# A change to a kernel

A Trainium2 kernel in Tile. Each change is traced through the code before it is run; then its result is given, and at the end why.

## The inputs

From the reference program:

~~~python
D_MODEL = 1024
BATCH = 1
SEQ = 512
DEPTH = 2
GRID_W = 64
CTX_LEN = 256
N_MIXERS = 2
N_ATTN_LAYERS = (DEPTH + 1) // 2
N_SSD_LAYERS = DEPTH // 2
EPS = 1e-6
HEAD_DIM = 64
N_HEADS = D_MODEL // HEAD_DIM
N_KV_HEADS = N_HEADS // 4
GQA_GROUP = N_HEADS // N_KV_HEADS
Q_DIM = N_HEADS * HEAD_DIM
KV_DIM = N_KV_HEADS * HEAD_DIM
QKV_DIM = Q_DIM + 2 * KV_DIM
Q_BLOCK = 128
ROPE_THETA = 10000.0
ROPE_AXIS_DIM = HEAD_DIM // 2
D_INNER = 2 * D_MODEL
SSM_HEAD_DIM = 64
N_SSM_HEADS = D_INNER // SSM_HEAD_DIM
N_SSM_GROUPS = 8
HEADS_PER_GROUP = N_SSM_HEADS // N_SSM_GROUPS
D_STATE = 128
D_CONV = 5
CHUNK = 128
GN = N_SSM_GROUPS * D_STATE
CONV_DIM = D_INNER + 2 * GN
SSD_IN_DIM = D_INNER + CONV_DIM + 2 * N_SSM_HEADS
D_FF = 2816
FFN_CONV = 3
kernel_name = "hybrid_gqa_ssd_prefix_dit_block"
~~~

The reference program's inputs, by name, type and shape:

~~~text
x: float32 [1, 512, 1024]
c: float32 [1, 1024]
ctx: float32 [1, 256, 1024]
c_ctx: float32 [1024]
ada_w: float32 [2, 1024, 6144]
ada_b: float32 [2, 6144]
norm_mix_w: float32 [2, 1024]
norm_ffn_w: float32 [2, 1024]
attn_w_qkv: float32 [1, 1024, 1536]
attn_q_norm: float32 [1, 64]
attn_k_norm: float32 [1, 64]
attn_w_o: float32 [1, 1024, 1024]
ssd_w_in: float32 [1, 1024, 6208]
ssd_conv_w: float32 [1, 5, 4096]
ssd_conv_b: float32 [1, 4096]
ssd_dt_bias_f: float32 [1, 8, 4]
ssd_dt_bias_b: float32 [1, 8, 4]
ssd_a_log_f: float32 [1, 8, 4]
ssd_a_log_b: float32 [1, 8, 4]
ssd_d: float32 [1, 8, 4]
ssd_norm_w: float32 [1, 2048]
ssd_w_out: float32 [1, 2048, 1024]
ffn_w_up: float32 [2, 1024, 5632]
ffn_conv_w: float32 [2, 3, 2816]
ffn_conv_b: float32 [2, 2816]
ffn_w_down: float32 [2, 2816, 1024]
~~~

## The kernel

This version passes the check below. Parts that the changes do not touch are left out, as marked.

~~~python
from contextlib import ExitStack
import numpy as np
import concourse.bass as bass
from concourse import mybir
P = 128
F32 = mybir.dt.float32
F32R = mybir.dt.float32r
AF = mybir.ActivationFunctionType
ALU = mybir.AluOpType
AX = mybir.AxisListType
PSUM = bass.MemoryType.PSUM
D = 1024
KT = D // P
L = 512
C = 256
T = L + C
HD = 64
NH = 16
NKV = 4
FF = 2816
NFT = FF // P
EPS = 1e-6
PC = {}
_n = 0
def _col(name, n):
    global _n
    PC[name] = _n
    _n += n
# ... lines 29 to 45 left out
NPAR = _n
CST_IDENT, CST_BLK, CST_SEL, CST_COS, CST_SIN = 0, 128, 130, 132, 132 + L
NCST = 132 + 2 * L
class Ctx:
    pass
def t3(g, name, dt=F32, n=T):
    return g.t3p.tile([P, n], dt, tag="t3", bufs=g.n3, name=name)
def t4(g, name, dt=F32):
    return g.p.tile([P, 1024], dt, tag="t4", bufs=10, name=name)
def _r(ap):
    return ap.bitcast(F32)
def split(g, src, hi, lo, lo_engine="dve", pin=False):
    nc = g.nc
    keep = g.tc.keep_in_program_order if pin else lambda i: i
    keep(nc.scalar.copy(hi, src))
    eng = nc.vector if lo_engine == "dve" else nc.gpsimd
    keep(eng.tensor_tensor(lo, src, _r(hi), ALU.subtract))
def load_w(g, dram, lo_engine="dve", pin=False):
    st = t4(g, "wst")
    wh = t4(g, "wh", F32R)
    wl = t4(g, "wl", F32R)
    g.nc.sync.dma_start(st, dram)
    split(g, st, wh, wl, lo_engine=lo_engine, pin=pin)
    return wh, wl
def mm3(g, w, outs, first, last):
    wh, wl = w
    mm = g.nc.tensor.matmul
    for out, (ah, al) in outs:
        mm(out, wh, ah, start=first, stop=False)
        mm(out, wh, al, start=False, stop=False)
    for out, (ah, al) in outs:
        mm(out, wl, ah, start=False, stop=last)
def ada(g, src, layer, chunks, m0, nm, big=True):
# ... lines 79 to 81 left out
    st = []
# ... lines 83 to 89 left out
    ps = Bank(g, "ps_ada")
# ... lines 91 to 95 left out
    tr = g.t3p.tile([P, 512], F32, tag="t2", bufs=6, name="ada_tr")[:, 0:n]
# ... lines 97 to 102 left out
def modulation(g, ps, layer, ch, m0, nm, nv=2):
    nc = g.nc
    c0 = PC[f"adab{layer}"] + ch * KT + m0
    md = g.mod[layer][ch][:, m0 : m0 + nm, :nv]
    nc.vector.tensor_tensor(md, ps, g.par[:, c0 : c0 + nm].unsqueeze(2).broadcast_to([P, nm, nv]), ALU.add)
    if ch in (1, 4):
        n0 = PC[("nmix" if ch == 1 else "nffn") + str(layer)] + m0
        nc.vector.scalar_tensor_tensor(g.moda[layer][ch][:, m0 : m0 + nm, :nv], md, 1.0,
                                       g.par[:, n0 : n0 + nm].unsqueeze(2).broadcast_to([P, nm, nv]),
                                       ALU.add, ALU.mult)
def ada_dve(g):
    nc = g.nc
    cb = g.t3p.tile([P, 2 * D], F32, name="cb")
    nc.sync.dma_start(cb, g.I["cflat"].broadcast_to([P, 2 * D]))
    follow(g, nc.scalar.activation(cb, cb, AF.Silu))
    for layer, ch, nv in [(0, 5, 2)] + [(1, ch, 2 if ch < 2 else 1) for ch in range(6)]:
        md = g.mod[layer][ch]
        for m in range(KT):
            w = g.t3p.tile([P, D], F32, tag="wada", bufs=3, name="wada")
            nc.sync.dma_start(w, g.I["adaT"][(ch + 1 if layer else 0) * KT + m])
            for v in range(nv):
                junk = g.t3p.tile([P, D], F32, tag="junk", bufs=1, name="junk")
# ... lines 125 to 128 left out
BREAK = object()
class Fill:
    def __init__(self):
        self.q, self.cool, self.left = [], {}, 0.0
    def add(self, gen):
        self.q.append(gen)
    def run(self, us):
        self.left = min(self.left, 0.0) + us
        self.cool = {g: n - 1 for g, n in self.cool.items() if n > 1}
        for g in list(self.q):
            while self.left > 0 and g not in self.cool:
                r = next(g, None)
                if r is None:
                    self.q.remove(g)
                    break
                if r is BREAK:
                    self.cool[g] = 3
                    self.left -= 1.0
                else:
                    self.left -= r
    def require(self, gen):
        for _ in gen:
            pass
        if gen in self.q:
            self.q.remove(gen)
    def drain(self):
        for g in self.q:
            for _ in g:
                pass
        self.q = []
def follow(g, bi):
    if g.last_act is not None:
        g.tc.add_manual_dep(bi.ins, g.last_act.ins.name, mybir.DependencyInfo(
            mybir.DependencyClass.NoSync, mybir.DependencyReason.DATA), reason="order of tables")
    g.last_act = bi
def ln_exp(g):
    follow(g, g.nc.scalar.preload_act_table_set("natural_log_exp_and_others"))
def rstd_rows(g, sq, n, cols, width, name, bank):
# ... lines 167 to 169 left out
    ps = bank(f"ss{name}")
    for t in range(nt):
        nc.tensor.matmul(ps[:, t * c : (t + 1) * c], sq[:, t * P : (t + 1) * P], cols, start=True, stop=True)
    small = lambda nm: g.p.tile([P, nt * c], F32, tag="rst", bufs=8, name=nm)
# ... lines 174 to 178 left out
    nc.vector.scalar_tensor_tensor(u, y, -0.5, u, ALU.mult, ALU.mult)
    rb = t3(g, f"rb{name}", n=n)
    wide = lambda v: v.unsqueeze(2).broadcast_to([P, nt * c, P // c])
    nc.vector.scalar_tensor_tensor(rb.rearrange("p (a b) -> p a b", b=P // c), wide(u), 1.5, wide(y), ALU.add, ALU.mult)
    yield BREAK
    out = []
    for t0 in range(0, nt, 4):
# ... lines 186 to 189 left out
def parts(x, a=0, b=1 << 30):
    x = x if isinstance(x, list) else [x]
    out, c = [], 0
    for ap in x:
        n = ap.shape[-1]
        lo, hi = max(a, c), min(b, c + n)
        if lo < hi:
            out.append((ap[:, lo - c : hi - c], lo - a, hi - a))
        c += n
    return out
def htiles(g, n, name):
    return tuple(g.p.tile([P, n], F32R, tag=f"h{n}", bufs=16, name=f"{p}{name}") for p in ("hh", "hl"))
def modulated(g, hl, x, rs, a, b, layer, ca, cb, v, m, pool=False):
    nc = g.nc
    n = b - a
    t = t3(g, "ht", n=n)
    for ap, c0, c1 in parts(x[m], a, b):
        nc.vector.scalar_tensor_tensor(t[:, c0:c1], ap, g.moda[layer][ca][:, m, v : v + 1], rs[:, c0:c1],
                                       ALU.mult, ALU.mult)
    bias = g.mod[layer][cb][:, m, v : v + 1]
    hi, lo = (h[:, a:b] for h in hl)
    if pool:
        nc.scalar.activation(t, t, AF.Identity, bias=bias)
        nc.scalar.copy(hi, t)
        nc.gpsimd.tensor_tensor(lo, t, _r(hi), ALU.subtract)
        return
    nc.scalar.activation(hi, t, AF.Identity, bias=bias)
    nc.vector.scalar_tensor_tensor(lo, t, bias, _r(hi), ALU.add, ALU.subtract)
SEGS = {1: [(1, 0, C)], 0: [(0, 0, L // 2), (0, L // 2, L)]}
def ending(streams):
    return [s for i in reversed(range(len(streams))) for s in SEGS[i]]
def S(g, name):
    return g.ps.tile([P, 1024], F32, tag="S", bufs=2, name=name)
def Bank(g, name):
    return g.ps.tile([P, 512], F32, tag="B", bufs=4, name=name)
class Norm:
    def __init__(self, g, layer, ca, cb, streams, name):
        self.g, self.a, self.name, self.streams = g, (layer, ca, cb), name, streams
        self.h = [[htiles(g, n, f"{name}{i}_{m}") for m in range(KT)] for i, (n, v) in enumerate(streams)]
        self.acc = {}
    def sq(self, seg, x, m):
        i, a, b = seg
        nc = self.g.nc
        sq = t3(self.g, f"sq{self.name}", n=b - a)
        for ap, c0, c1 in parts(x[i][m], a, b):
            nc.scalar.activation(sq[:, c0:c1], ap, AF.Square)
        if m in (0, 6):
            self.acc[seg, m] = sq
            return
        acc = self.acc[seg, 6 if m == 7 else 0]
        (nc.vector if m == 7 else nc.gpsimd).tensor_tensor(acc, acc, sq, ALU.add)
        if m == 7:
            nc.vector.tensor_tensor(acc, acc, self.acc[seg, 0], ALU.add)
    def gen(self, seg, x, lag=2):
        i, a, b = seg
        g, nc, n = self.g, self.g.nc, b - a
        for _ in range(lag):
# ... lines 247 to 249 left out
        for _ in range(lag):
            yield
        rs = t3(g, f"rs{self.name}", n=n)
        nc.scalar.copy(rs, next(rows)[0][:, :n])
        for m in range(KT):
            modulated(g, self.h[i][m], x[i], rs, a, b, *self.a, self.streams[i][1], m,
                      pool=m in ((1, 4) if a else (1, 3, 5, 7)))
            yield
def gemm_in(g, tiles, h, off, segs):
    for run in segs:
        for ps, w in tiles:
            for k in range(KT):
                ks = slice(k * P, (k + 1) * P)
                mm3(g, (w[0][:, ks], w[1][:, ks]),
                    [(ps[:, off[i] + a : off[i] + b], tuple(t[:, a:b] for t in h[i][k])) for i, a, b in run],
                    k == 0, k == KT - 1)
                yield
def firsts(g, *units):
    return [load_w(g, u) for u in units]
def first_tiles(g, ws, norm, bg):
    ends = ending(norm.streams)
    tiles = [(S(g, "ps_first"), w) for w in ws]
    for _ in gemm_in(g, tiles, norm.h, (0, L), [[s] for s in ends]):
        next(bg, None)
    for _ in bg:
        pass
    return [ps for ps, _ in tiles]
def attention(g, fill, X, late):
    nc, I = g.nc, g.I
    S64 = slice(0, 64), slice(64, 128)
    Bk, Sb = (lambda name: Bank(g, name)), (lambda name: S(g, name))
    t2 = lambda name, dt=F32: g.t3p.tile([P, 512], dt, tag="t2", bufs=6, name=name)
    g.h = [[htiles(g, n, f"a{i}_{m}") for m in range(KT)] for i, n in enumerate((L, C))]
    hl, hc = g.h
    kn = g.par[:, PC["kn"] : PC["kn"] + 1]
    ET = mybir.EngineType
# ... lines 286 to 291 left out
    def slab_tile(name):
        if not spare:
            return t3(g, name, F32R)
        tag, bufs, n = spare.pop(0)
        return g.t3p.tile([P, n], F32R, tag=tag, bufs=bufs, name=name)[:, :W6]
    def slab():
        k = len(slabs)
        slabs.append(None)
        st = t4(g, "wst")[:, :W6]
        nc.sync.dma_start(st, I["wslab"][k])
        yield
        slabs[k] = hi, lo = slab_tile("wsh"), slab_tile("wsl")
        split(g, st, hi, lo, lo_engine="pool" if k < 7 else "dve")
    loads = [slab() for _ in range(KT)]
    xs = [[X[:, m, c0:c1] for m in range(KT)] for c0, c1 in ((0, L), (L, T))]
    next(mods[0])
    next(loads[0])
    nc.sync.dma_start(g.cst, I["cst"][:, :CST_COS])
    for m in range(1, 5):
        next(mods[m])
        next(loads[m])
        if m == 2:
            for a in range(0, KT, 4):
                nc.sync.dma_start(X[:, a : a + 4, L:], I["ctxT"][a * P : (a + 4) * P].rearrange("(k p) t -> p k t", p=P))
    warm = Bk("warm")
    def warmth(n):
        for _ in range(n):
            nc.tensor.matmul(warm[:, :P], g.ones, g.ones, start=True, stop=True)
    warmth(38)
    acc = t3(g, "acc", n=L)
    for m in range(KT):
        sq = t2("sql") if m else acc
        nc.scalar.activation(sq, xs[0][m], AF.Square)
        if m:
            nc.vector.tensor_tensor(acc, acc, sq, ALU.add)
    norm = rstd_rows(g, acc, L, g.ones[:, :1], D, "a", Bk)
    g.qn8 = g.const.tile([P, 1], F32, name="qn8")
    nc.vector.tensor_scalar(g.qn8, g.par[:, PC["qn"] : PC["qn"] + 1], HD ** -0.5, None, ALU.mult)
    e = g.p.tile([P, 2 * KT], F32, name="silu")
# ... lines 331 to 338 left out
    rsl, _, _ = next(norm)
    next(mods[0])
    next(loads[0], None)
    modulated(g, hl[0], xs[0], rsl, 0, L, 0, 1, 0, 0, 0)
    rs_ps, rsl = rsl, t3(g, "rsl", n=L)
    nc.scalar.copy(rsl, rs_ps)
    pl = [Sb("ps_l") for _ in range(2)]
    pl = [pl[j // 2][:, (j % 2) * 512 : (j % 2) * 512 + 512] for j in range(4)] + [Bk("ps_l"), Bk("ps_l")]
    def k_step(m, j, out, h):
        ks = slice(j * P, (j + 1) * P)
        mm3(g, tuple(w[:, ks] for w in slabs[m]), [(out, h[m])], m == 0, m == KT - 1)
    for m in range(KT):
        if 1 <= m < KT - 5 + 1:
            next(mods[m + 5 - 1])
            next(loads[m + 5 - 1])
        if m == 1:
            sqc = t3(g, "sqc", n=C)
        if m in (1, 2):
            for a in range(4 * m - 4, 4 * m):
# ... lines 358 to 361 left out
        if m == 3:
            norm = rstd_rows(g, sqc, C, g.ones[:, :1], D, "a", Bk)
            next(norm)
        if m == 4:
            rsc = t3(g, "rsc", n=C)
            pt, _, _ = next(norm)
            nc.scalar.copy(rsc, pt[:, :C])
        for j in range(6):
            if m + 1 < KT and j == 0:
                next(mods[m + 1])
            k_step(m, j, pl[j], hl)
            if m + 1 < KT:
                if j == 0:
                    next(loads[m + 1], None)
                if j == 0 + 1:
                    next(mods[m + 1])
                    modulated(g, hl[m + 1], xs[0], rsl, 0, L, 0, 1, 0, 0, m + 1)
            if m >= 4 and j == 1:
                for a in (2 * m - 8, 2 * m - 7):
                    modulated(g, hc[a], xs[1], rsc, 0, C, 0, 1, 0, 1, a, pool=True)
    for _ in mods:
        next(_, None)
    man.__exit__(None, None, None)
    nc.sync.dma_start(g.cs, I["cst"][:, CST_COS:])
    raw = [t3(g, f"raw{j}") for j in range(6)]
    for j in range(6):
        nc.scalar.copy(raw[j][:, :L], pl[j])
    wv = []
    vt = [g.t3p.tile([P, NKV * HD], F32, name=f"v{t}") for t in range(T // P)]
    def values():
        for t in range(T // P):
            h, c0 = (hl, t * P) if t < 4 else (hc, t * P - L)
            ps = Bk("ps_v")
            for k in range(KT):
                w = tuple(w[:, (k % 4) * 256 : (k % 4 + 1) * 256] for w in wv[k // 4])
                ah, al = (a[:, c0 : c0 + P] for a in h[k])
                for i, (s, mv) in enumerate(((ah, w[0]), (ah, w[1]), (al, w[0]))):
                    nc.tensor.matmul(ps[:, :256], s, mv, start=k == 0 and i == 0, stop=k == KT - 1 and i == 2)
                yield 0.32
            nc.scalar.copy(vt[t], ps[:, :256])
    def normed(qs, gain, eng):
        sq = t3(g, "qsq")
        nc.scalar.activation(sq, qs, AF.Square)
        nc.scalar.activation(qs, qs, AF.Identity, scale=gain)
        sw = t2("qsw")
        for b in range(4):
            nc.sync.dma_start(sw[32 * (b ^ 1) : 32 * (b ^ 1) + 32], qs[32 * b : 32 * b + 32, :L])
        eng.tensor_tensor(qs[:, :L], qs[:, :L], g.cos, ALU.mult)
        eng.tensor_tensor(sw, sw, g.sin, ALU.mult)
        eng.tensor_tensor(qs[:, :L], qs[:, :L], sw, ALU.add)
        for r in rstd_rows(g, sq, T, g.blk, HD, "q", Bk):
            if r is not BREAK:
                pt, c0, c1 = r
                nc.vector.tensor_tensor(qs[:, c0:c1], qs[:, c0:c1], pt[:, : c1 - c0], ALU.mult)
            yield BREAK
    k2 = {}
    def keys(j, qs, eng):
        yield from normed(qs, kn, eng)
        nat = t3(g, f"kh{j}", F32R), t3(g, f"kl{j}", F32R)
        swp = t3(g, f"khs{j}", F32R), t3(g, f"kls{j}", F32R)
        split(g, qs, *nat)
        for a, b in zip(swp, nat):
            for e in range(2):
                nc.sync.dma_start(_r(a)[S64[e]], _r(b)[S64[1 - e]])
        k2[2 * j], k2[2 * j + 1] = (nat, swp), (swp, nat)
        yield 0
    qprep = {}
    def queries(p, qs, eng):
        if qs is None:
            w = load_w(g, I["wq"][p - 4], lo_engine="pool")
            yield BREAK
            qs = t3(g, "qs")
            for h, c0, n in ((hc, L, C), (hl, 0, L)):
                ps = Bk("ps_q")
                for k in range(KT):
                    ks = slice(k * P, (k + 1) * P)
                    mm3(g, (w[0][:, ks], w[1][:, ks]), [(ps[:, :n], h[k])], k == 0, k == KT - 1)
                    yield 3 * n / 2400
                nc.scalar.copy(qs[:, c0 : c0 + n], ps[:, :n])
            yield BREAK
        yield from normed(qs, g.qn8, eng)
        qprep[p] = t3(g, "qh", F32R), t3(g, "ql", F32R)
        split(g, qs, *qprep[p])
        yield 0
    onesr = g.const.tile([P, P], F32R, name="onesr")
    nc.scalar.copy(onesr, g.ones)
    id2 = g.const.tile([P, HD], F32, name="id2")
    for h in S64:
        nc.gpsimd.tensor_copy(id2[h], g.ident[h, h])
    small = lambda name, dt=F32: g.p.tile([P, 2, T // P], dt, tag="mx", bufs=4, name=name)
    class Pair:
        def __init__(self, p):
            self.p, self.kv = p, p // 2
            self.todo = []
        def maxima(self):
            qh, kh = qprep[self.p][0], [h for h, _ in k2[self.kv]]
            lat, ctx, mz = small("ma"), small("mb"), small("mz")
            def scores(ts, k0, n, out):
                ps = Sb("ps_m")
                for i, t in enumerate(ts):
                    for e in range(2):
                        nc.tensor.matmul(ps[:, 512 * e + n * i : 512 * e + n * i + n], qh[S64[e], t * P : (t + 1) * P],
                                         kh[e][S64[e], k0 : k0 + n], start=True, stop=True)
                nc.vector.reduce_max(out[:, :, ts[0] : ts[-1] + 1], ps.rearrange("p (e t k) -> p e t k", e=2, k=n),
                                     axis=AX.X, negate=True)
            scores((4, 5), L, C, lat)
            nc.vector.tensor_copy(ctx[:, :, 4:], lat[:, :, 4:])
            yield
            for t in (0, 2):
                scores((t,), 0, L, lat)
                yield
                scores((t + 1,), 0, L, lat)
                yield
                scores((t, t + 1), L, C, ctx)
                if t:
                    for e in range(2):
                        for h in range(2):
                            nc.vector.tensor_tensor(mz.rearrange("p h t -> p t h")[S64[e], :, h], lat[S64[h], e],
                                                    ctx[S64[h], e], ALU.min)
                    self.diag = g.t3p.tile([P, T], F32R, tag="mrow", bufs=2, name=f"diag{self.p}")
                    v = self.diag.rearrange("p (t h q) -> p t h q", h=2, q=64)
                    for h in range(2):
                        nc.vector.tensor_tensor(v[:, :, h], id2.unsqueeze(1).broadcast_to([P, T // P, 64]),
                                                mz[:, h].unsqueeze(2).broadcast_to([P, T // P, 64]), ALU.mult)
                yield
        def steps(self):
            (qh, ql), kk = qprep[self.p], k2[self.kv]
            po = acc = None
            o = g.t3p.tile([P, T], F32, tag="o", bufs=2, name=f"o{self.p}")
            def values(po, pr, t, off, n, first, last):
                v = vt[t][:, self.kv * HD : (self.kv + 1) * HD]
                for e in range(2):
                    nc.tensor.matmul(po[S64[e], :n], v, pr[:, 512 * e + off : 512 * e + off + n], start=first, stop=last)
            def final(po, ps, acc, out):
                n = out.shape[-1]
                for e in range(2):
                    nc.tensor.matmul(ps[S64[e], :n], g.ones[:, :HD], acc[:, n * e : n * e + n], start=True, stop=True)
                y, u = t2("y")[:, :n], t2("u")[:, :n]
                nc.scalar.activation(y, ps, AF.Ln)
                nc.scalar.activation(y, y, AF.Exp, scale=-1.0)
                nc.vector.tensor_tensor(out, po, y, ALU.mult)
                nc.vector.scalar_tensor_tensor(u, ps, -1.0, y, ALU.mult, ALU.mult)
                nc.vector.scalar_tensor_tensor(out, u, 2.0, out, ALU.add, ALU.mult)
            def later_lat(po, pr, t, acc):
                values(po, pr, t, 0, L, t == 0, t == 5)
                if t == 5:
                    final(po, Bk("ps_sum"), acc, o[:, :L])
            def later_ctx(pr, acc):
                pc = Bk("ps_oc")
                for t in range(2):
                    values(pc, pr, 4 + t, C * t, C, t == 0, t == 1)
                final(pc[:, :C], pc[:, C:], acc, o[:, L:])
                if self.p < 6:
                    nc.sync.dma_start(odram[self.p], o)
            prev = None
            for t in range(7):
                ps, pr = Sb("ps_s"), g.t3p.tile([P, 1024], F32, tag="pr", bufs=3, name="pr")
                for q0, n, k0, off in (((0, L, t * P, 0),) if t < 6 else ((L, C, L, 0), (L, C, L + P, C))):
                    q, k = slice(q0, q0 + n), slice(k0, k0 + P)
                    outs = [ps[:, 512 * e + off : 512 * e + off + n] for e in range(2)]
                    for i, (a, b) in enumerate(((0, qh), (1, qh), (0, ql))):
                        for e in range(2):
                            nc.tensor.matmul(outs[e], kk[e][a][S64[e], k], b[S64[e], q], start=i == 0, stop=False)
                    for e in range(2):
                        nc.tensor.matmul(outs[e], onesr[S64[e]], self.diag[S64[e], q], start=False, stop=True)
                nc.scalar.activation(pr, ps, AF.Exp)
                if t == 0:
                    po = Bk("ps_o")
                elif t == 1:
                    acc = g.t3p.tile([P, 1024], F32, tag="acc", bufs=1, name="acc")
                    nc.vector.tensor_tensor(acc, prev, pr, ALU.add)
                elif t < 6:
                    nc.vector.tensor_tensor(acc, acc, pr, ALU.add)
                else:
                    acc = t2("accc")
                    halves = pr.rearrange("p (e k q) -> p e k q", e=2, k=2)
                    nc.vector.tensor_tensor(acc.rearrange("p (e q) -> p e q", e=2), halves[:, :, 0], halves[:, :, 1], ALU.add)
                prev = pr
                yield (lambda t=t, pr=pr, po=po, acc=acc: later_lat(po, pr, t, acc)) if t < 6 else (
                    lambda pr=pr, acc=acc: later_ctx(pr, acc))
            g.o.append(o)
    early = [keys(0, raw[0], nc.vector), queries(0, raw[1], nc.vector)]
    for n, j in enumerate((0, 1, 2, 4, 5, 3)):
        ps = Bk("ps_c")
        for k in range(KT):
            k_step(k, j, ps[:, :C], hc)
        nc.scalar.copy(raw[j][:, L:], ps[:, :C])
        if n in (1, 3):
            wv.append(load_w(g, I["wv"][len(wv)], pin=True))
        for i in {1: "k", 2: "q", 3: "kk", 4: "qqk", 5: "q"}.get(n, ""):
            next(early[i == "q"])
    vals = values()
    for gen in early:
        for _ in gen:
            next(vals)
            next(vals)
    qgen = {p: queries(p, raw[{1: 2, 2: 4, 3: 5}[p]] if p < 4 else None, nc.gpsimd) for p in range(1, 8)}
    kgen = keys(1, raw[3], nc.gpsimd)
    g.oT = []
    odram = [g.dp.tile([P, T], F32, name=f"odram{p}") for p in range(6)]
    def osplit(p):
        hl_, hc_ = htiles(g, L, f"ol{p}"), htiles(g, C, f"oc{p}")
        o = g.o[p]
        if p < 6:
            o = t3(g, f"od{p}")
            nc.sync.dma_start(o, odram[p])
        split(g, o[:, :L], *hl_)
        split(g, o[:, L:T], *hc_)
        g.oT.append((hl_, hc_))
    adas = list(fill.q)
    fill.q = [kgen if o == "k" else adas.pop(0) if o == "a" else qgen[int(o)] for o in "123a4k5a6a7aaa"]
    g.o = []
    pairs = [Pair(p) for p in range(NH // 2)]
    m = pairs[0].maxima()
    for i, _ in enumerate(vals):
        if i % 5 == 2:
            next(m, None)
        if i % 6 == 5:
            next(qgen[1], None)
    for _ in m:
        pass
    late_step = None
    for p in range(NH // 2):
        m = iter(())
        if p < 7:
            fill.require(qgen[p + 1])
            if p == 3:
                fill.require(kgen)
            m = pairs[p + 1].maxima()
        us = 1.75 if p < 6 else 2.9
        for t, todo in enumerate(pairs[p].steps()):
            next(m, None)
            if late_step:
                late_step()
            late_step = todo
            if t == 0:
                if p == 6:
                    for i in range(5):
                        osplit(i)
                    late()
            if p == 7 and t == 3:
                osplit(5)
                osplit(6)
            fill.run(us)
    late_step()
    osplit(7)
def down(g, ws, acts, gate, streams, x, order, norm=None, ms=range(KT), side=iter(())):
    nc = g.nc
    bg = iter(())
    for group in order:
        for m in ms:
            cols = slice(m * P, (m + 1) * P)
            ps = [(i, a, b, Bank(g, f"ps_d{i}")[:, : b - a]) for i, a, b in group]
            for i, a, b, o in ps:
                for k, (wh, wl) in enumerate(ws):
                    mm3(g, (wh[:, cols], wl[:, cols]), [(o, tuple(t[:, a:b] for t in acts[k][i]))],
                        k == 0, k == len(ws) - 1)
            for i, a, b, o in ps:
                for ap, c0, c1 in parts(x[i][m], a, b):
                    v = streams[i][1]
                    nc.vector.scalar_tensor_tensor(ap, o[:, c0:c1], gate[:, m, v : v + 1], ap, ALU.mult, ALU.add)
                if norm:
                    norm.sq((i, a, b), x, m)
            next(bg, None)
            next(side, None)
        if norm:
            for _ in bg:
                pass
            bg = norm.gen(group[0], x, 2)
    return bg
def ffn(g, layer, streams, x, h, first, nxt=None, side=iter(()), after=()):
    nc, I = g.nc, g.I
    ns = len(streams)
    tot = sum(n for n, _ in streams)
    off = [0, L]
    cw = [g.par[:, PC[f"fw{layer}{t}"] : PC[f"fw{layer}{t}"] + NFT] for t in range(3)]
    cb = g.par[:, PC[f"fb{layer}"] : PC[f"fb{layer}"] + NFT]
    whole = [[(i, 0, n) for i, (n, _) in enumerate(streams)]]
    def gemm(t):
        if t % NFT == 0:
            ps = first[t // NFT]
        else:
            w = load_w(g, I["wup"][layer, t])
            if t % NFT == 1:
                out = []
                for i in range(ns):
                    ps = Bank(g, "ps_up1")
                    for _ in gemm_in(g, [(ps, w)], h, (0, 0), [[s] for s in whole[0] if s[0] == i]):
                        pass
                    out.append((ps, [i]))
                return [(ps[:, : streams[i][0]], off[i], off[i] + streams[i][0], i) for ps, (i,) in out]
            ps = S(g, "ps_up")
            for _ in gemm_in(g, [(ps, w)], h, off, [[s] for s in whole[0]]):
                pass
        return [(ps[:, :tot], 0, tot, None)]
    def up(f):
        pg = gemm(f)
        cv = t3(g, "cv", n=tot)
        w0, w1, w2 = (c[:, f : f + 1] for c in cw)
        for ps, a, b, _ in pg:
# ... lines 662 to 667 left out
        follow(g, nc.scalar.activation(cv, cv, AF.Silu))
        some = (2, 2, 2, 3)[f] if ns > 1 and f < 4 else 1
        for _ in range(some):
            next(side, None)
        pu = gemm(NFT + f)
        for _ in range(some):
            next(side, None)
        hd = t3(g, "hd", n=tot)
        for ps, a, b, _ in pu:
            nc.vector.tensor_tensor(hd[:, a:b], cv[:, a:b], ps, ALU.mult)
        hi, lo = t3(g, "hdh", F32R, n=tot), t3(g, "hdl", F32R, n=tot)
        split(g, hd, hi, lo)
        return [(hi[:, off[i] : off[i] + streams[i][0]], lo[:, off[i] : off[i] + streams[i][0]]) for i in range(ns)]
    gate = g.mod[layer][5]
    segs, f = [], 0
    for n in [3] + [2] * 8 + [3] if nxt else [2] * 11:
        segs.append(range(f, f + n))
        f += n
    acts, pend, wf = {}, None, []
    def flush(fs, order, norm=None, after=None):
        ws = [load_w(g, I["wdown"][layer, f * P : (f + 1) * P]) for f in fs]
        if after:
            wf.extend(firsts(g, *after))
        return down(g, ws, [acts.pop(f) for f in fs], gate, streams, x, order, norm, side=side)
    for fs in segs:
        for j, f in enumerate(fs):
            acts[f] = up(f)
            if j == 0 and pend:
                flush(pend, whole)
        pend = fs
    for _ in side:
        pass
    if nxt:
        ln_exp(g)
    return flush(pend, [[s] for s in ending(streams)], nxt, after), wf
def ssd(g, x, norm, wf, bg, close):
    nc, I, tc = g.nc, g.I, g.tc
# ... lines 705 to 708 left out
    pool = lambda n, **k: ph.enter_context(tc.tile_pool(name=n, bufs=1, **k))
    dp = pool("dram", space=bass.MemoryType.DRAM)
    xd = dp.tile([D, L], F32, name="xd")
    for m in range(KT):
        nc.sync.dma_start(xd[m * P : (m + 1) * P], x[0][m])
    close()
    g.t3p, g.n3 = pool("pt"), 9
    TW = L + 2 + C
    t3 = lambda g, nm, dt=F32: g.t3p.tile([P, TW], dt, tag="t3", bufs=g.n3, name=nm)
    t2 = lambda nm, dt=F32, n=512: g.t3p.tile([P, n], dt, tag="t2", bufs=39, name=nm)
    small = lambda nm, shape: g.t3p.tile(shape, F32, name=nm)
    tok = lambda t: slice(t * P + (2 if t >= 4 else 0), (t + 1) * P + (2 if t >= 4 else 0))
    def gemm(w, streams):
        ps = S(g, "ps_in")
        for _ in gemm_in(g, [(ps, w)], h, (0, L), [[(i, 0, (L, C)[i])] for i in streams]):
            pass
        return ps
    H2 = 64
    ps = ps_dt
# ... lines 728 to 730 left out
    TH = T // 2
    r64 = lambda nm: t3(g, nm)[:, :TH]
    e, u, d0, dt = r64("dte"), r64("dtu"), r64("dtd"), r64("dt")
    for i in range(2):
        hs, src = slice(i * H2, (i + 1) * H2), ps[i * H2 : (i + 1) * H2, i * TH : (i + 1) * TH]
        nc.scalar.activation(e[hs], src, AF.Abs, bias=par("dtb", 0)[hs])
        nc.scalar.activation(dt[hs], src, AF.Relu, bias=par("dtb", 0)[hs])
# ... lines 738 to 752 left out
    for i in range(0, P, H2):
        f, b = slice(i, i + 32), slice(i + 32, i + 64)
        nc.vector.tensor_tensor_scan(acs[f], msk[f], la[f], 0.0, ALU.mult, ALU.add)
        nc.vector.tensor_tensor_scan(acs[b, ::-1], msk[b], la[b, ::-1], 0.0, ALU.mult, ALU.add)
    follow(g, nc.scalar.activation(la, acs, AF.Exp))
    ad, ead = dp.tile([H2, L], F32, name="ad"), dp.tile([H2, L], F32, name="ead")
    for dst, src in ((ad, acs), (ead, la)):
        nc.sync.dma_start(dst[:, :TH], src[:H2])
        nc.sync.dma_start(dst[:, TH:], src[H2:, : L - TH])
    raws = [small(f"raw{i}", [P, TW + 4]) for i in range(2)]
    for r in raws:
        for c0 in (0, L + 2, TW + 2):
            nc.vector.memset(r[:, c0 : c0 + 2], 0.0)
    raw_n = [0]
    late = []
    def conv(ps, j, both, cv):
        raw = raws[raw_n[0] % 2]
        raw_n[0] += 1
        n = TW if both else L
        nc.scalar.copy(raw[:, 2 : 2 + L], ps[:, :L])
        if both:
            nc.scalar.copy(raw[:, L + 4 : L + 4 + C], ps[:, L:T])
        nc.scalar.activation(cv, raw[:, 2 : 2 + n], AF.Identity, scale=par("sw2", j), bias=par("sb", j))
        for tap in (0, 1, 3, 4):
            i = nc.vector.scalar_tensor_tensor(cv, raw[:, tap : tap + n], par(f"sw{tap}", j), cv, ALU.mult, ALU.add)
            while late:
                g.tc.add_manual_dep(i.ins, late.pop().ins.name, mybir.DependencyInfo(
# ... lines 780 to 782 left out
    class Group:
        pass
    def inproj(gi):
        G = Group()
        ld = lambda i: load_w(g, I["win"][6 * gi + i])
        G.x = []
        for j in range(2):
            ps = ps_x0 if gi == j == 0 else gemm(ld(j), (1, 0))
            G.x.append(conv(ps, 2 * gi + j, True, t3(g, "xf")))
            yield G
        for name, i, st in (("B", 2, (1, 0)), ("C", 3, (0,))):
            ps = gemm(ld(i), st)
            yield None
            setattr(G, name, conv(ps, 8 * i + gi, i == 2, t3(g, "Bf") if i == 2 else t2("Cf")))
            yield G
        G.z = []
        for j in range(2):
            ps = gemm(ld(4 + j), (0,))
            z = t2("z")
            follow(g, nc.scalar.activation(z, ps[:, :L], AF.Silu))
            G.z.append(z)
            yield G
    c4 = lambda ap: ap.rearrange("p (c t) -> p c t", t=P)
    gated = []
    acc = [None]
    def core(gi, G):
        xt = g.t3p.tile([P, nt, 256], F32, tag="xt", bufs=1, name="xt")
        for t0, t1 in ((0, 2), (2, 4), (4, nt)):
            pt = Bank(g, "ps_xt")
            for t in range(t0, t1):
                for j in range(2):
                    c0 = (t - t0) * 256 + j * P
                    nc.tensor.transpose(pt[:, c0 : c0 + P], G.x[j][:, tok(t)], g.ident)
            nc.scalar.copy(xt[:, t0:t1].rearrange("p a b -> p (a b)"), pt[:, : (t1 - t0) * 256])
        yield
        Bt = t3(g, "Bt")
        for t0, t1 in ((0, 4), (4, nt)):
            pt = Bank(g, "ps_bt")
            for t in range(t0, t1):
                nc.tensor.transpose(pt[:, (t - t0) * P : (t - t0 + 1) * P], G.B[:, tok(t)], g.ident)
            nc.scalar.copy(Bt[:, t0 * P : t1 * P], pt[:, : (t1 - t0) * P])
        def weighted(d, t0, t1):
            w = t3(g, "xw")[:, : (t1 - t0) * 256].rearrange("p (t r q) -> p t r q", r=4, q=HD)
            h0 = d * 32 + 4 * gi
            nc.vector.tensor_tensor(w, xt[:, t0:t1].rearrange("p t (r q) -> p t r q", q=HD),
                                    dw[:, t0:t1, h0 : h0 + 4].unsqueeze(3).broadcast_to([P, t1 - t0, 4, HD]), ALU.mult)
            return {t: w[:, t - t0].rearrange("p r q -> p (r q)") for t in range(t0, t1)}
        st = []
        def state(i, xw):
            ps = Bank(g, "ps_st")
# ... lines 833 to 838 left out
            if i == 0:
                nc.scalar.copy(hn, ps)
            else:
                nc.gpsimd.tensor_tensor(hn.rearrange("p (d r q) -> p d r q", d=2, r=4),
                                        st[-1].rearrange("p (d r q) -> p d r q", d=2, r=4),
                                        dec[:, i, :, 4 * gi : 4 * gi + 4].unsqueeze(3).broadcast_to([P, 2, 4, HD]),
                                        ALU.mult)
                nc.vector.tensor_tensor(hn, hn, ps, ALU.add)
            st.append(hn)
        xw = [weighted(0, 4, 6), weighted(1, 4, 6)]
        yield
        pc = Bank(g, "ps_cb")
        for c in range(4):
            cs = slice(c * P, (c + 1) * P)
            nc.tensor.matmul(pc[:, cs], G.B[:, cs], G.C[:, cs], start=True, stop=True)
        cb = t2("cb")
        nc.scalar.copy(cb, pc)
        state(0, xw)
        xw = [weighted(0, 0, 3), weighted(1, 1, 4)]
        W = []
        for r in range(4):
            hd = 4 * gi + r
            E = []
            for d in range(2):
                row = d * 32 + hd
                e = t2("E")
                nc.sync.dma_start(e, ad[row : row + 1, :].broadcast_to([P, L]))
                nc.gpsimd.affine_select(c4(e), c4(e), pattern=[[0, 4], [1 - 2 * d, P]], compare_op=ALU.is_ge,
                                        fill=-1e30, base=0, channel_multiplier=2 * d - 1)
                for c in range(4):
                    cs = slice(c * P, (c + 1) * P)
                    follow(g, nc.scalar.activation(e[:, cs], e[:, cs], AF.Exp, bias=nacs[:, c, row : row + 1]))
                    if d == 0:
                        nc.scalar.activation(e[:, cs], e[:, cs], AF.Identity, scale=dtT[:, c, row : row + 1])
                if d:
                    nc.gpsimd.tensor_tensor(c4(e), c4(e), dtT[:, :4, row : row + 1].broadcast_to([P, 4, P]), ALU.mult)
                E.append(e)
            nc.vector.tensor_tensor(E[0], E[0], E[1], ALU.add)
            W.append(E[0])
        yield
        for i in range(1, 4):
# ... lines 880 to 883 left out
        for pr in range(2):
            ec = []
            for d in range(2):
                e = t2("ec")
                for k in range(2):
                    row = d * 32 + 4 * gi + 2 * pr + k
                    nc.sync.dma_start(e[64 * k : 64 * k + 64], ead[row : row + 1, :].broadcast_to([64, L]))
                ec.append(e)
            for d in range(2):
                po = Bank(g, "ps_yo")
                for c in range(4):
                    s = st[3 - c if d else c]
                    c0 = d * 256 + pr * P
                    nc.tensor.matmul(po[:, c * P : (c + 1) * P], s[:, c0 : c0 + P], G.C[:, c * P : (c + 1) * P],
                                     start=True, stop=True)
                late.append(nc.vector.tensor_tensor(ec[d], ec[d], po, ALU.mult))
            nc.gpsimd.tensor_tensor(ec[0], ec[0], ec[1], ALU.add)
            py = Bank(g, "ps_y")
            for c in range(4):
                cs = slice(c * P, (c + 1) * P)
                for e in range(2):
                    r = 2 * pr + e
                    nc.tensor.matmul(py[64 * e : 64 * e + 64, cs], xt[:, c, r * HD : (r + 1) * HD], W[r][:, cs],
                                     start=True, stop=True)
            y = G.x[pr][:, :L]
            late.append(nc.vector.scalar_tensor_tensor(y, y, par("sd", 2 * gi + pr), py, ALU.mult, ALU.add))
            nc.vector.tensor_tensor(y, y, ec[0], ALU.add)
            nc.vector.tensor_tensor(G.z[pr], G.z[pr], y, ALU.mult)
            sq = t2("ysq")
            nc.scalar.activation(sq, G.z[pr], AF.Square)
            if acc[0] is None:
                acc[0] = sq
            else:
                nc.gpsimd.tensor_tensor(acc[0], acc[0], sq, ALU.add)
            gated.append(G.z[pr])
            yield
    prev = iter(())
    for gi in range(8):
        i = -1
        for G in inproj(gi):
            if G is None:
                next(prev, None)
                continue
# ... lines 927 to 964 left out
    xn = [[g.p.tile([P, C], F32, tag="h256", bufs=16, name=f"x{m}{i}") for i in range(2)] for m in range(KT)]
# ... lines 966 to 969 left out
    def ysplit():
        j = len(ys)
        w = par("snw", j)
        hi, lo = htiles(g, L, f"y{j}") if j < 8 else (t2("yh", F32R), t2("yl", F32R))
        nc.scalar.activation(hi, gated[j], AF.Identity, scale=w)
        nc.vector.scalar_tensor_tensor(lo, gated[j], w, _r(hi), ALU.mult, ALU.subtract)
        ys.append((hi, lo))
    gate = g.mod[1][2]
    rs = t2("rsy")
    def add_out(m, ps, a, b):
        t = t2("wot")
        nc.vector.scalar_tensor_tensor(t[:, a:b], ps, gate[:, m, 0:1], rs[:, a:b], ALU.mult, ALU.mult)
        for ap, c0, c1 in parts(xn[m], a, b):
            nc.vector.tensor_tensor(ap, ap, t[:, a + c0 : a + c1], ALU.add)
    po = [S(g, "ps_wo") for _ in range(2)]
    pm = [po[i // 2][:, (i % 2) * 512 : (i % 2) * 512 + L] for i in range(4)]
    def m_tile(m, ws, ps, a, b, ks, bg=iter(())):
        for k in ks:
            c0 = (k % 8) * P
            mm3(g, tuple(w[:, c0 : c0 + P] for w in ws[k // 8]), [(ps, tuple(t[:, a:b] for t in ys[k]))],
                k == 0, k == 15)
            if k % 2:
                next(bg, None)
# ... lines 993 to 1027 left out
        _, a, b = seg
# ... lines 1029 to 1033 left out
        for _ in bg:
# ... lines 1035 to 1039 left out
def body(nc, tc, I, out, dbg=None):
    g = Ctx()
    g.nc, g.tc, g.I = nc, tc, I
    g.last_act, g.tables = None, False
    es = ExitStack()
    pool = lambda n, st=es, **k: st.enter_context(tc.tile_pool(name=n, bufs=1, **k))
    g.const, g.p = pool("const"), pool("p")
    g.ps = g.t3p = None
    phx, pha = ExitStack(), ExitStack()
    X = pool("x", phx).tile([P, KT, T], F32, name="X")
    g.t3p, g.n3 = pool("pa", pha), 18
    g.dp = pool("adram", pha, space=bass.MemoryType.DRAM)
    g.ps = pool("ps", space=PSUM)
    cst = g.cst = g.const.tile([P, CST_COS], F32, name="cst")
    g.cs = g.t3p.tile([P, 2 * L], F32, name="cs")
    g.cos, g.sin = g.cs[:, :L], g.cs[:, L:]
    g.par = g.const.tile([P, NPAR], F32, name="par")
# ... lines 1057 to 1061 left out
    g.ones = g.const.tile([P, P], F32, name="ones")
    nc.vector.memset(g.ones, 1.0)
    g.sc32 = g.const.tile([P, KT, 32], F32, name="sc32")
# ... lines 1065 to 1067 left out
    g.mod = [[g.const.tile([P, KT, 2], F32, name=f"mod{i}{c}") for c in range(6)] for i in range(2)]
    g.moda = [{c: g.const.tile([P, KT, 2], F32, name=f"moda{i}{c}") for c in (1, 4)} for i in range(2)]
    fill = Fill()
# ... lines 1071 to 1074 left out
    def project(fs):
        ws = [load_w(g, I["w_o"][f * P : (f + 1) * P]) for f in fs]
        yield 0
        for i in range(2):
            for m in range(KT):
                down(g, ws, [g.oT[f] for f in fs], g.mod[0][2], streams, x, [[(i, 0, streams[i][0])]], ms=[m])
                yield 3 * len(fs) * streams[i][0] / 2400
    def late():
        for fs in ((0, 1, 2), (3, 4), (5, 6, 7))[:-1]:
            fill.add(project(fs))
# ... lines 1085 to 1095 left out
    def dump():
        for m in range(KT):
            for i in range(2):
                nc.sync.dma_start(out[m * P : (m + 1) * P, i * L : i * L + streams[i][0]], x[i][m])
        return phf.close(), phx.close(), es.close()
# ... lines 1101 to 1106 left out
    def close():
        phf.close()
        phx.close()
# ... lines 1110 to 1115 left out
        for ap, c0, c1 in parts(x[0][m]):
# ... lines 1117 to 1119 left out
def host(inputs):
    f = {k: np.asarray(v) for k, v in inputs.items()}
    ct = np.ascontiguousarray
    def tilesM(w):
        return ct(w.reshape(KT, P, -1, P).transpose(2, 1, 0, 3)).reshape(-1, P, KT * P)
    par = np.zeros((P, NPAR), np.float32)
    def put(name, v):
        v = np.ascontiguousarray(v).reshape(-1, P).T
        par[:, PC[name] : PC[name] + v.shape[1]] = v
# ... lines 1129 to 1140 left out
    for nm, key in (("alog", "ssd_a_log"), ("dtb", "ssd_dt_bias")):
        par[:, PC[nm]] = np.tile(np.concatenate([f[key + "_f"][0].reshape(-1), f[key + "_b"][0].reshape(-1)]), 2)
# ... lines 1143 to 1149 left out
    par[:, PC["qn"]] = np.tile(f["attn_q_norm"][0][perm], 2)
    par[:, PC["kn"]] = np.tile(f["attn_k_norm"][0][perm], 2)
# ... lines 1152 to 1167 left out
    cst[:, CST_COS : CST_COS + L] = np.tile(cos, (4, 1))
# ... lines 1169 to 1177 left out
        "wq": tilesM(wqkv[:, 4 * P : NH * HD]),
# ... lines 1179 to 1187 left out
def kernel(**inputs):
# ... lines 1189 to 1193 left out
    aps = {
        k[3:]: nc.dram_tensor(k, a.shape, mybir.dt.from_np(a.dtype), kind="ExternalInput").ap()
        for k, a in arrays.items()
    }
    out = nc.dram_tensor("out_dram", (D, L), F32, kind="ExternalOutput").ap()
# ... lines 1199 to 1203 left out
~~~

## The check

Each version is built for the chip and then run in the instruction-level simulator with its race detector on. The run must end, and the outputs must be finite and agree with the reference within bounds. A version can fail by a data race, a semaphore race, a deadlock, NaN or inf, wrong values, a read of memory that it has not written, or a refusal by the build. The simulator fills memory that was never written with NaN and refuses most reads of bytes that still belong to an earlier tile. Tile gives a tile its slot at its first write; tiles of one tag take their slots in the order in which the code first writes them, while other ready work may be reordered; a deadlock over slots is found when the kernel is built.

## Change 1, to the kernel above

~~~diff
--- before.py
+++ after.py
@@ -426,19 +426,24 @@
         k2[2 * j], k2[2 * j + 1] = (nat, swp), (swp, nat)
         yield 0
     qprep = {}
-    def queries(p, qs, eng):
-        if qs is None:
-            w = load_w(g, I["wq"][p - 4], lo_engine="pool")
-            yield BREAK
-            qs = t3(g, "qs")
-            for h, c0, n in ((hc, L, C), (hl, 0, L)):
-                ps = Bk("ps_q")
-                for k in range(KT):
-                    ks = slice(k * P, (k + 1) * P)
-                    mm3(g, (w[0][:, ks], w[1][:, ks]), [(ps[:, :n], h[k])], k == 0, k == KT - 1)
-                    yield 3 * n / 2400
-                nc.scalar.copy(qs[:, c0 : c0 + n], ps[:, :n])
-            yield BREAK
+    qraw = {p: raw[j] for p, j in ((0, 1), (1, 2), (2, 4), (3, 5))}
+    def qproj(p):
+        st = t4(g, "wst")
+        nc.sync.dma_start(st, I["wq"][p - 4])
+        yield
+        w = t4(g, "wh", F32R), t4(g, "wl", F32R)
+        split(g, st, *w, lo_engine="pool")
+        yield
+        qs = qraw[p] = t3(g, "qs")
+        for h, c0, n in ((hc, L, C), (hl, 0, L)):
+            ps = Bk("ps_q")
+            for k in range(KT):
+                ks = slice(k * P, (k + 1) * P)
+                mm3(g, (w[0][:, ks], w[1][:, ks]), [(ps[:, :n], h[k])], k == 0, k == KT - 1)
+                yield 3 * n / 2400
+            nc.scalar.copy(qs[:, c0 : c0 + n], ps[:, :n])
+    def queries(p, eng):
+        qs = qraw[p]
         yield from normed(qs, g.qn8, eng)
         qprep[p] = t3(g, "qh", F32R), t3(g, "ql", F32R)
         split(g, qs, *qprep[p])
@@ -540,7 +545,7 @@
                 yield (lambda t=t, pr=pr, po=po, acc=acc: later_lat(po, pr, t, acc)) if t < 6 else (
                     lambda pr=pr, acc=acc: later_ctx(pr, acc))
             g.o.append(o)
-    early = [keys(0, raw[0], nc.vector), queries(0, raw[1], nc.vector)]
+    early = [keys(0, raw[0], nc.vector), queries(0, nc.vector)]
     for n, j in enumerate((0, 1, 2, 4, 5, 3)):
         ps = Bk("ps_c")
         for k in range(KT):
@@ -555,7 +560,7 @@
         for _ in gen:
             next(vals)
             next(vals)
-    qgen = {p: queries(p, raw[{1: 2, 2: 4, 3: 5}[p]] if p < 4 else None, nc.gpsimd) for p in range(1, 8)}
+    qgen = {p: queries(p, nc.gpsimd) for p in range(1, 8)}
     kgen = keys(1, raw[3], nc.gpsimd)
     g.oT = []
     odram = [g.dp.tile([P, T], F32, name=f"odram{p}") for p in range(6)]
@@ -568,8 +573,40 @@
         split(g, o[:, :L], *hl_)
         split(g, o[:, L:T], *hc_)
         g.oT.append((hl_, hc_))
-    adas = list(fill.q)
-    fill.q = [kgen if o == "k" else adas.pop(0) if o == "a" else qgen[int(o)] for o in "123a4k5a6a7aaa"]
+    adas, fill.q = list(fill.q), []
+    items = [adas.pop(0) if o == "a" else qproj(int(o)) for o in "a4a567aaa"]
+    tails = []
+    def stream():
+        for it in items[:2]:
+            next(it)
+        yield
+        for i, it in enumerate(items):
+            if i + 2 < len(items):
+                next(items[i + 2])
+            if i + 1 < len(items) and i + 1 in (1, 3, 4, 5):
+                next(items[i + 1])
+            if i in (1, 3, 4, 5):
+                yield from it
+            else:
+                next(it)
+                tails.append([2, it])
+                yield 1.95
+    def spread(us):
+        nonlocal owed
+        for e in list(tails):
+            e[0] -= 1
+            if e[0] == 0:
+                for _ in e[1]:
+                    pass
+                tails.remove(e)
+        owed += us
+        while owed > 0:
+            r = next(side, None)
+            if r is None:
+                return
+            owed -= r
+    owed, side = 0.0, stream()
+    prep = {0: qgen[3], 1: kgen, 2: qgen[4], 3: qgen[5], 4: qgen[6], 5: qgen[7]}
     g.o = []
     pairs = [Pair(p) for p in range(NH // 2)]
     m = pairs[0].maxima()
@@ -578,17 +615,22 @@
             next(m, None)
         if i % 6 == 5:
             next(qgen[1], None)
-    for _ in m:
-        pass
+        if i in (12, 26, 30, 34):
+            next(qgen[2], None)
+        if i == 20:
+            next(side)
+    for gen in (m, qgen[1], qgen[2]):
+        for _ in gen:
+            pass
     late_step = None
     for p in range(NH // 2):
         m = iter(())
         if p < 7:
-            fill.require(qgen[p + 1])
-            if p == 3:
-                fill.require(kgen)
             m = pairs[p + 1].maxima()
-        us = 1.75 if p < 6 else 2.9
+        if p == 6:
+            for gen in (side, *(e[1] for e in tails)):
+                for _ in gen:
+                    pass
         for t, todo in enumerate(pairs[p].steps()):
             next(m, None)
             if late_step:
@@ -602,7 +644,15 @@
             if p == 7 and t == 3:
                 osplit(5)
                 osplit(6)
-            fill.run(us)
+            if p < 6:
+                if t in (0, 3, 4, 5):
+                    next(prep[p])
+                if t == 6:
+                    for _ in prep[p]:
+                        pass
+                spread(1.04)
+            else:
+                fill.run(2.9)
     late_step()
     osplit(7)
 def down(g, ws, acts, gate, streams, x, order, norm=None, ms=range(KT), side=iter(())):
~~~

### Trace

1. Hunks in order.
   - `queries` loses its projection. `qproj(p)` now loads, splits, and runs `mm3` into `Bk("ps_q")` (tags `t4`, `B`, `t3`). `qraw` maps a pair to its raw tile.
   - `early` and `qgen` call `queries(p, eng)`.
   - `fill.q` is emptied. `items` is built from `"a4a567aaa"`, with `stream`, `spread`, `tails` and `prep` beside it.
   - The value loop also advances `qgen[2]` and takes the first step of `side`.
   - The pair loop drops `fill.require`, uses `prep[p]` and `spread(1.04)` for p < 6, and drains `side` and `tails` at p == 6.

2. Do the yields of `queries` fit the new calls to `next`? In `normed`, `rstd_rows` yields one printed BREAK and then its pieces from `range(0, 6, 4)`, which is two. `queries` adds `yield 0`, giving four. The string cases `"k"`, `"q"`, `"kk"`, `"qqk"`, `"q"` also take exactly four of each without a default, so four exist. `if t in (0, 3, 4, 5): next(prep[p])` takes four, and t == 6 finishes the generator. This closes.

3. Are `qprep` and `k2` there before the maxima?
   - Pair 1 needs `qgen[1]` and pair 2 needs `qgen[2]`. Both are finished by `for gen in (m, qgen[1], qgen[2])`.
   - Pair 3's maxima run at p = 2, and `qgen[3]` ends at p = 0, t = 6.
   - Pair 4's maxima run at p = 3 and read `k2[2]`. `kgen` ends at p = 1 and `qgen[4]` at p = 2.
   - Pair 7's maxima run at p = 6, and `qgen[7]` ends at p = 5.

4. Is `qraw[4]` set when `qs = qraw[p]` runs at p = 2, t = 0? Fourteen `spread(1.04)` calls come first, 14.56 in all.
   - `side` was started by `if i == 20: next(side)`, which consumed the bare yield.
   - Item 0 costs 1.95. Item 1 costs 8·0.32 + 8·0.64 = 7.68, so it ends at 9.63.
   - Item 2 ends at 11.58, q5 at 19.26 (needed after 21.84), q6 at 26.94 (after 29.12), and q7 at 34.62 (after 36.40).
   - Each name is set before its reader.

5. Are load and split done before the matmuls of `qproj`? For q4, `items[:2]` runs the load and `next(items[1])` at i = 0 runs the split. For q5, the load is at i = 1 and the split at i = 2. For q6 they are at i = 2 and 3, and for q7 at i = 3 and 4. `yield from it` therefore starts at the projection. The split's subtract is on GpSimd over SBUF operands, which is legal.

6. Do the 18 `t3` slots hold?
   - At p = 1: four for the first keys, six for q1 to q3, raw[3], qs4, and four new key tiles make 16.
   - At p = 2: eight key tiles, four for q2 and q3, qs4, qs5, and two for q4 make 16.
   - At p = 3: eight, four for q3 and q4, qs5, qs6, and two for q5 make 16.
   - The temporaries `sq` and `rb` are read before the split writes the new pair, so no cycle follows from these counts. The `t4` slots used by `ada` depend on its left-out lines.

7. Do the ada generators all still run?
   - Before: `adas.pop(0) if o == "a"` over `"123a4k5a6a7aaa"`. Its a's stand after 3, after 5, after 6, and three after 7. That is six pops, and each must succeed or the passing kernel would stop with an index error. So `fill.q` held at least six generators on entry.
   - After: `"a4a567aaa"` has a's at indices 0, 2, 6, 7 and 8. That is five pops over nine items, which agrees with `i in (1, 3, 4, 5)` for the queries.

8. Does anything else run the sixth?
   - `adas, fill.q = list(fill.q), []` leaves the remaining element only in the local `adas`, which no later printed line of `attention` reads.
   - `late()` adds only `project(fs)`. `fill.drain` walks `fill.q`, which no longer has it. The p == 6 drain covers only `side` and `tails`.
   - The last generator is therefore never started. Its DMA, its matmuls into `ps_ada` and its call of `modulation` are not emitted.

9. What does it write?
   - The body of `ada` and the lines that fill `fill` are left out, so the exact slice cannot be read off.
   - `modulation` writes `g.mod[layer][ch][:, m0 : m0 + nm, :nv]` and, for chunks 1 and 4, `g.moda`.
   - `ada_dve` covers (0, 5) and all of layer 1. Attention's own norm uses chunks 0 and 1 of layer 0, whose `mods` advance in the first loops. Layer 0 chunks 2, 3 and 4 remain.
   - `project` reads `g.mod[0][2]` as its gate. Chunks 3 and 4 of layer 0 have the shape of the FFN norm's bias and scale in `modulated`.
   - Three chunks over six generators suggests half a chunk each, the last being four columns of one chunk. Popping keeps order, so the lost one is the last.

10. Would the missing columns be read? `Norm.gen` runs `for m in range(KT)` and `modulated` reads `g.moda[layer][ca][:, m, v : v + 1]` and `g.mod[layer][cb][:, m, v : v + 1]` for every m. The tiles are in the `const` pool, with no other printed writer for those columns. The read meets bytes never written, which the simulator fills with NaN.

11. Other places. A tail counted `[2, it]` ends two spreads after its matmuls. The last ada starts near 38.5 of 43.68, so tails are finished before p == 6. A `ps_q` bank opened during `steps` is one of four `B` slots, released by the `nc.scalar.copy` that ends each half. Neither place gives an earlier failure on the printed lines.

12. Weighing. Steps 2 to 6 close. The one fault is the ada generator dropped in steps 7 and 8, certain on every schedule. That its columns are needed is inferred from the readers, since the building lines are left out. The forecast is a read of modulation columns that nothing wrote, showing as NaN if it is let through.

Verdict before the run: it reads memory that it has not written, or goes out of bounds (chance of passing: 12 in 100).

### Result

The version read memory that it had not written, or went out of bounds.

~~~text
RuntimeError: Attempt to read data for sbuf tensor moda04_99 (id: 25) accessed memory that's uninitialized
~~~

## Trying a fix

Steps 7 and 8 found this: five pops leave the sixth ada generator behind. `moda04_99` is `g.moda[0][4]`, the scale that step 10's `modulated` reads. The repair must run that generator; one more "a" at the string's end keeps the indices (1, 3, 4, 5) on the queries.

~~~diff
--- before.py
+++ after.py
@@ -575,5 +575,5 @@
         g.oT.append((hl_, hc_))
     adas, fill.q = list(fill.q), []
-    items = [adas.pop(0) if o == "a" else qproj(int(o)) for o in "a4a567aaa"]
+    items = [adas.pop(0) if o == "a" else qproj(int(o)) for o in "a4a567aaaa"]
     tails = []
     def stream():
~~~

The sixth pop matches the count that the passing kernel used. The new item is reached after a cost of 40.47, at spread 39 of 42, and its tail ends at spread 41, before the drain at p == 6. Its load is one more user of `t4`, likely no denser than the three adas already in a row. A fault behind the failed read remains possible, but the message lies well past attention's build. Chance of passing: 88 in 100.

The patched version passed the check.

The run confirms that restoring the sixth pop cures the fault; the patched version was not run on a chip. It takes back no part of the change. That `t4` use is "likely no denser" rests on left-out lines of `ada`. The p == 6 drain also merits mending: `*(e[1] for e in tails)` is read before `side` is drained, so a tail added by that drain would be lost.

## Why change 1 failed

The deciding rule is the checker's: for most reads, bytes must be written before they are read. Before the change, one pop for each "a" of `"123a4k5a6a7aaa"` put all the needed generators back into `fill.q`. The message does not name the reading instruction; that it is the FFN norm's is likely. A chip would be harmed too (not run): the code would scale by whatever those bytes hold.

The trace in hindsight. The forecast was right, by the real cause; steps 7 and 8 decided it, and the patched version bears them out. Step 9 rested on left-out lines: "Three chunks over six generators suggests half a chunk each" is a guess. The message confirms layer 0, chunk 4, and settles that its columns are read, but not that four are lost. Step 8's list of what the generator would emit also rests on the unseen body of `ada`. Step 11's count holds: the last ada starts at 38.52, in spread 38, and its tail ends in spread 40 of 42. The trace passed over the early reading of `tails`, harmless by that count and, with the tenth item, still harmless.

To carry over. When a change rebuilds a work queue from a string or list, count the pops against the old version, and check that every generator that writes a tile read later is still run through those writes, ahead of the code that reads them.
